# A change to a kernel

A Trainium2 kernel in raw Bass. Each change is traced through the code before it is run; then its result is given, and at the end why.

## The inputs

From the reference program:

~~~python
D_MODEL = 1024
BATCH = 1
SEQ = 512
DEPTH = 1
HEAD_DIM = 64
N_HEADS = 8
N_KV_HEADS = 2
GROUP = N_HEADS // N_KV_HEADS
WINDOW = 128
BLOCK = 128
ATTN_SCALE = HEAD_DIM ** -0.5
ATTN_WIDTH = N_HEADS * HEAD_DIM
KV_WIDTH = N_KV_HEADS * HEAD_DIM
CONV_GROUPS = 8
CONV_WIDTH = CONV_GROUPS * 64
CONV_K = 3
IN_WIDTH = ATTN_WIDTH + 2 * KV_WIDTH + 3 * CONV_WIDTH + 2 * D_MODEL
D_FF = 2816
FFN_CONV_K = 3
NORM_EPS = 1e-5
DEPTH_2 = 2
CHUNK = 64
MIX_WIDTH = D_MODEL
ATT_HEADS = 8
ATT_HEAD_DIM = 64
ATT_WIDTH = ATT_HEADS * ATT_HEAD_DIM
LEFT_CHUNKS = 8
BAND = (LEFT_CHUNKS + 1) * CHUNK
REL_CLIP = 256
RET_HEADS = 4
RET_HEAD_DIM = 128
RET_WIDTH = RET_HEADS * RET_HEAD_DIM
SPLIT_WIDTHS = (ATT_WIDTH, ATT_WIDTH, ATT_WIDTH, ATT_WIDTH,
                RET_WIDTH, RET_WIDTH, RET_WIDTH, RET_WIDTH)
IN_WIDTH_2 = sum(SPLIT_WIDTHS)
EPS = 1e-6
ROPE_BASE = 10000.0
NEG_INF = -1e30
_drawn_inputs = setup_inputs
def setup_inputs(seed=0):
    out = dict(first_inputs(seed))
    for name, value in second_inputs(seed + 1).items():
        if name != "x":
            out[name + "_2"] = value
    return out
def setup_inputs(seed=0):
    import zlib
    import numpy as np
    out = dict(_drawn_inputs(seed))
    spreads = {}
    factors = {'sinks': 7.599, 'ffn_norm': 2.922, 'rel_bias_2': 8.0, 'final_gain_2': 2.867}
    for name, (base, spread) in spreads.items():
        noise = np.random.default_rng([zlib.crc32(name.encode()), seed]).standard_normal(out[name].shape)
        drawn = base * np.exp(spread * noise) if base else spread * noise
        out[name] = __import__('jax').numpy.asarray(drawn.astype(out[name].dtype))
    for name, factor in factors.items():
        out[name] = (out[name] * factor).astype(out[name].dtype)
    return out
~~~

## The kernel

This version passes the check below. Parts that the changes do not touch are left out, as marked.

~~~python
import numpy as np
import concourse.bass as bass
from concourse import mybir
from contextlib import ExitStack
def block_then_hybrid_layers(
    nc, x, mix_norm, w_in, b_in, sinks, conv_w, w_attn_branch, w_conv_branch, w_out, ffn_norm, w_up,
    ffn_conv_w, w_down, final_norm, positions_2, norm_gain_2, w_in_2, w_out_2, rel_rev, final_gain_2,
    const_a, const_d, out,
):
    F32 = mybir.dt.float32
    F32R = mybir.dt.float32r
    I32 = mybir.dt.int32
    ALU = mybir.AluOpType
    ACT = mybir.ActivationFunctionType
    class Counter:
        def __init__(self, sem):
            self.sem, self.n = sem, 0
    class Line(Counter):
        def __init__(self, sem):
            super().__init__(sem)
            self.items, self.past = [], {}
        def put(self, ins, after, done, step):
# ... lines 23 to 27 left out
            self.past.update(need)
            if done is not None:
                done.n += step
            self.items.append(([(s.sem, v) for s, v in need.items()], ins, done, step))
            return (done, done.n) if done is not None else None
        def play(self, e):
            for waits, ins, done, step in self.items:
                for sem, val in waits:
                    e.wait_ge(sem, val)
                i = ins(e)
                if done is not None:
                    i.then_inc(done.sem, step)
    def flat(toks):
        if toks is None:
            return
        if isinstance(toks, tuple) and len(toks) == 2 and isinstance(toks[0], Counter):
            yield toks
            return
        for t in toks:
            yield from flat(t)
    ctx = ExitStack()
    with ctx:
        sem = lambda n: ctx.enter_context(nc.semaphore(n))
        PE, DV, AC, PO, SP = (Line(sem("s_" + n)) for n in ("pe", "dve", "act", "pool", "sp"))
        top = [(nc.sbuf_base + 31) // 32 * 32]
        limit = nc.sbuf_usable_end // 32 * 32
        def at(name, floats, off, dt=F32):
            assert off + 4 * floats <= limit, (name, off + 4 * floats, limit)
            return nc.alloc_sbuf_tensor_at(name, [128, floats], dt, offset=off)
        def sb(name, floats, dt=F32):
            off = top[0]
            top[0] += (4 * floats + 31) // 32 * 32
            return at(name, floats, off, dt)
        NRAW, NW = 5, 4
        RAW = sb("raw", NRAW * 1024)
        WHI = sb("whi", NW * 1024, F32R)
        WLO = sb("wlo", NW * 1024, F32R)
        H = sb("h", 4096)
        x0_off = top[0]
        X0H, X0L = sb("x0h", 4096, F32R), sb("x0l", 4096, F32R)
        x1_off = top[0]
        X1H, X1L = sb("x1h", 4096, F32R), sb("x1l", 4096, F32R)
        XTM = at("xtm", 4096, x1_off)
        RB = sb("rb", 512)
        CA = sb("ca", 456)
        ones_off = top[0]
        ONESR = sb("ones", 128, F32R)
        FOLD = at("fold", 128, ones_off)
        COLS = sb("cols", 288)
        STAT = sb("stat", 272)
        SMX = sb("smx", 64)
        ROT = sb("rot", 1024)
        DEC = sb("dec", 2048)
        TMP = sb("tmp", 3072)
        pool_off = top[0]
        def pool_plan(prefix, plan):
            off, got = pool_off, []
            for name, floats, dt in plan:
                got.append(at(prefix + name, floats, off, dt))
                off += (4 * floats + 31) // 32 * 32
            return got
        XMH, XML, PA, PTA, ZC, ROWS = pool_plan("a_", [
            ("xmh", 4096, F32R), ("xml", 4096, F32R), ("p", 1024, F32), ("pt", 2048, F32R),
            ("zc", 514 * 2 + 512 * 2, F32), ("rows", 384, F32)])
        RX = at("rx", 512, (pool_off + 4 * (4096 * 2 + 1024 + 2048 + 514 * 2 + 512 * 2 + 384) + 31) // 32 * 32)
        _, UB, CB = pool_plan("f_", [("sums", 2048, F32), ("u", 4 * 514, F32), ("c", 4 * 512, F32)])
        SETS, PB, PTB, S2, MB = pool_plan("b_", [
            ("sets", 8192, F32R), ("p", 2560, F32), ("pt", 2560, F32R),
            ("s2", 1024, F32), ("m", 1024, F32)])
        SUMS = at("sums", 1024, pool_off)
        SQ = at("sq", 1024, pool_off + 4 * 1024)
        NRM = at("nrm", 96, pool_off + 4 * 4096)
        RB2 = at("rb2", 512, x1_off + 4 * (4096 + 5 * 512))
        RC = at("rc", 512, x1_off + 4 * (4096 + 6 * 512))
        RS = at("rs", 512, x1_off + 4 * (4096 + 7 * 512))
        GAIN = at("gain", 1024, x0_off)
        OUTB = at("outb", 4096, x0_off + 4 * 4096)
        DIAG = at("diag", 1024, pool_off + 4 * 4608, F32R)
        YB = at("yb", 512, pool_off - 4 * 512)
        PS = [ctx.enter_context(nc.psum_tensor(f"ps{i}", [128, 512], F32)) for i in range(8)]
        bank_free = {i: [] for i in range(8)}
        def claim(bank):
            free, bank_free[bank] = bank_free[bank], None
            assert free is not None, bank
            return free
        ONES = ONESR[:, :].bitcast(F32)
        IDENT = CA[:, 0:128]
        MASKN = CA[:, 128:384]
        INVF = CA[:, 384:385]
        SGN = CA[:, 385:386]
        TWOPI = CA[:, 386:387]
        AHEAD = CA[:, 387:451]
        TURN = [part * 2.0 ** (-12 * i - 12) for i, part in enumerate((0x28B, 0xE60, 0xDB9, 0x391, 0x054))]
        def f32(ap):
            return ap.bitcast(F32)
        def act(o, i, func=ACT.Copy, scale=1.0, bias=None, accum=None, after=()):
            kw = {"scale": scale}
            if bias is not None:
                kw["bias"] = bias
            if accum is not None:
                kw["accum_out"] = accum
            return AC.put(lambda e: e.activation(o, i, func, **kw), after, AC, 1)
        def tt(o, a, b, op, after=(), on=DV):
            return on.put(lambda e: e.tensor_tensor(o, a, b, op), after, on, 1)
        def stt(o, a, s, b, op0, op1, after=()):
            return DV.put(lambda e: e.scalar_tensor_tensor(o, a, s, b, op0, op1), after, DV, 1)
        def ts(o, a, s1, s2, op0, op1=None, after=(), on=DV):
            if op1 is None:
                return on.put(lambda e: e.tensor_scalar(o, a, s1, None, op0), after, on, 1)
            return on.put(lambda e: e.tensor_scalar(o, a, s1, s2, op0, op1), after, on, 1)
        def copy(o, a, after=(), on=DV):
            return on.put(lambda e: e.tensor_copy(o, a), after, on, 1)
        def ttr(o, a, b, op0, op1, init, accum, after=()):
            return DV.put(lambda e: e.tensor_tensor_reduce(o, a, b, 1.0, init, op0, op1, accum), after, DV, 1)
        def blocks(o, i, after=()):
            return DV.put(lambda e: e.transpose(o, i), after, DV, 1)
        def add_up(o, i, after=()):
            return DV.put(lambda e: e.tensor_reduce(o, i, mybir.AxisListType.X, ALU.add), after, DV, 1)
        def memset(o, v, after=(), on=PO):
            return on.put(lambda e: e.memset(o, v), after, on, 1)
        def mm(o, l, r, start, stop, after=(), mark=False):
            return PE.put(lambda e: e.matmul(o, l, r, start=start, stop=stop), after, PE if mark else None, 1)
        def tr(o, i, ident, after=(), mark=False):
            return PE.put(lambda e: e.transpose(o, i, ident), after, PE if mark else None, 1)
        def dma(o, i, done, after=()):
            return SP.put(lambda e: e.dma_start(o, i), after, done, 16)
        agenda, step_no, n_prod = {}, [0], [0]
        def later(n, work):
            agenda.setdefault(step_no[0] + n, []).append(work)
        def begin(work):
            n = next(work, None)
            if n is not None:
                later(n, work)
        def step():
            step_no[0] += 1
            for work in agenda.pop(step_no[0], []):
                begin(work)
        def hook():
            n_prod[0] += 1
            if n_prod[0] % 8 == 0:
                step()
        def at_once(work):
            for _ in work:
                pass
        def halves_later(hi, lo, src, after, free=()):
            th = act(hi, src, after=[after, free])
            yield 1
            return th, tt(lo, src, f32(hi), ALU.subtract, after=[after, th, free])
        class Slots:
            def __init__(self, aps):
                self.aps, self.free, self.i = aps, [[] for _ in aps], -1
            def take(self):
                self.i += 1
                k = self.i % len(self.aps)
                free, self.free[k] = self.free[k], None
                assert free is not None
                return k, self.aps[k], free
        def cols(n, used=[0]):
            used[0] += n
            assert used[0] <= 272
            return STAT[:, used[0] - n:used[0]]
        plan = []
        def kview(w):
            return w.rearrange("(k p) c -> p k c", p=128)
        def plan_fm(w, m, k0=0, nk=8, on_pool=False):
            plan.append(([(0, nk, kview(w)[:, k0:k0 + nk, 128 * m:128 * m + 128])], nk, 128, on_pool))
        def plan_tm(w, k0, c0, nk, n):
            plan.append(([(0, nk, kview(w)[:, k0:k0 + nk, c0:c0 + n])], nk, n, False))
        raw_sems = [Counter(sem(f"s_raw{i}")) for i in range(NRAW)]
        class Stream:
            def __init__(self):
                self.n_dma = self.n_split = self.n_take = 0
                self.raw, self.lo_read, self.hi, self.lo, self.done = {}, {}, {}, {}, {}
            def load(self):
                i = self.n_dma
                if i >= len(plan):
                    return
                self.n_dma += 1
                parts, nk, nc_, _ = plan[i]
                base = 1024 * (i % NRAW)
                for k0, k1, src in parts:
                    dst = RAW[:, base + k0 * nc_:base + k1 * nc_].rearrange("p (k c) -> p k c", c=nc_)
                    self.raw[i] = dma(dst, src, raw_sems[i % NRAW], after=self.lo_read.get(i - NRAW, ()))
            def split(self):
                i = self.n_split
                if i >= len(plan):
                    return
                self.n_split += 1
                parts, nk, nc_, on_pool = plan[i]
                n = nk * nc_
                raw = RAW[:, 1024 * (i % NRAW):1024 * (i % NRAW) + n]
                hi = WHI[:, 1024 * (i % NW):1024 * (i % NW) + n]
                lo = WLO[:, 1024 * (i % NW):1024 * (i % NW) + n]
                free = self.done.get(i - NW, ())
                self.hi[i] = act(hi, raw, after=[self.raw[i], free])
                yield 1
                self.lo[i] = tt(lo, raw, f32(hi), ALU.subtract, after=[self.raw[i], free, self.hi[i]],
                                on=PO if on_pool else DV)
                self.lo_read[i] = self.lo[i]
                self.load()
            def take(self):
                i = self.n_take
                self.n_take += 1
                nk, nc_ = plan[i][1:3]
                b = 1024 * (i % NW)
                v = lambda t: t[:, b:b + nk * nc_].rearrange("p (k c) -> p k c", c=nc_)
                return i, v(WHI), v(WLO)
        W = Stream()
        def product(w, bank, ks, start, stop, last=False, by_k=False):
            i, wh, wl = w
            o = PS[bank][:, :]
# ... lines 239 to 253 left out
            def __init__(self, hi, lo):
                self.hi = hi[:, :].rearrange("p (k c) -> p k c", c=512)
                self.lo = lo[:, :].rearrange("p (k c) -> p k c", c=512)
                self.th, self.tl = {}, {}
            def ks(self, a, b, w0=0):
                return [(w0 + k - a, self, k) for k in range(a, b)]
# ... lines 260 to 262 left out
        T = Slots([TMP[:, 512 * i:512 * i + 512] for i in range(5)])
        def tiles(a):
            return a.rearrange("p (t c) -> p t c", c=128)
        def rsqrt_of(src, n, scale, eps, after, on=DV, c=None):
# ... lines 267 to 284 left out
        def make_diag(r, after):
            c = cols(8)
            rh, rl = c[:, 0:4], c[:, 4:8]
            t = copy(rh.bitcast(F32R), r, after=after)
            t = tt(rl, r, rh, ALU.subtract, after=t)
            for i, part in enumerate((rh, rl)):
                d = tiles(DIAG[:, 512 * i:512 * i + 512])
                t = tt(d, IDENT.unsqueeze(1).broadcast_to([128, 4, 128]), part.unsqueeze(2).broadcast_to([128, 4, 128]),
                       ALU.mult, after=[t, diag_free])
            return t
        def spread_rows(dst, tdiag, bank, free=()):
            mm(PS[bank][:, :], ONESR[:, :], DIAG[:, 0:512], True, False, after=[tdiag, t_ones, claim(bank)])
            tp = mm(PS[bank][:, :], ONESR[:, :], DIAG[:, 512:1024], False, True, mark=True)
            diag_free[:] = [tp]
            ta = act(dst, PS[bank][:, :], after=[tp, free])
            bank_free[bank] = [ta]
            return ta
        def token_sums(n, bank):
            turned = blocks(SQ[:, 0:512 * n], SUMS[:, 0:512 * n], after=[sums_tok[i] for i in range(n)])
            part = SUMS[:, 0:16 * n]
            t = add_up(part, SQ[:, 0:512 * n].rearrange("p (j b) -> p j b", b=32), after=turned)
            yield
            o = PS[bank][:, 0:16 * n]
            yield o, mm(o, FOLD[:, :], part, True, True, after=[t, va["fold"], claim(bank)], mark=True)
        def spread(dst, r, after):
            return blocks(dst.rearrange("p (j b) -> p j b", b=32), r.unsqueeze(2).broadcast_to([128, 16, 32]), after)
        def by_token(r, after):
            o = cols(4)
            for i in range(4):
                t = act(o[32 * i:32 * i + 32, :], r[32 * i:32 * i + 32, i::4], after=after)
            return o, t
        d_x = [Counter(sem(f"s_x{t}")) for t in range(4)]
        d_c = Counter(sem("s_c"))
        d_id = Counter(sem("s_id"))
        d_mix = Counter(sem("s_mix"))
        d_rows = Counter(sem("s_rows"))
        d_snk = Counter(sem("s_snk"))
        d_pos = Counter(sem("s_pos"))
        d_dec = Counter(sem("s_dec"))
        d_m = [Counter(sem(f"s_m{i}")) for i in range(2)]
        d_gain = Counter(sem("s_gain"))
        d_out = Counter(sem("s_out"))
        win, wab, wcb, wo, wup, wdn = w_in[0], w_attn_branch[0], w_conv_branch[0], w_out[0], w_up[0], w_down[0]
        for m in [4, 5, 0, 1, 2, 3]:
            plan_fm(win, m)
        for j in range(4):
            for m in (14 + j, 10 + j, 6 + j):
                plan_fm(win, m, on_pool=m % 2 == 0)
        for m in range(9):
            if m < 8:
                plan_fm(win, 18 + m)
                plan_fm(win, 26 + m)
            if m:
                c = slice(128 * (m - 1), 128 * m)
                plan.append(([(0, 4, kview(wab)[:, :, c]), (4, 8, kview(wcb)[:, :, c])], 8, 128, False))
        for m in range(8):
            plan_fm(wo, m)
        PARTS = [(0, 6), (6, 14), (14, 22)]
# ... lines 343 to 348 left out
        for l in range(2):
# ... lines 350 to 353 left out
            for m in order:
                if m == "v":
                    c0 = next(v_cols)
                    plan_tm(wi2, 0, c0, 4, 256)
                    plan_tm(wi2, 4, c0, 4, 256)
                else:
                    plan_fm(wi2, m)
# ... lines 361 to 363 left out
            else:
                for half in range(2):
                    for k0 in range(0, 8, 2):
                        plan_tm(wo2, k0, 512 * half, 2, 512)
        x2 = x[0].rearrange("(t p) c -> p t c", p=128)
        xt = XTM[:, :].rearrange("p (t c) -> p t c", c=1024)
        rows = [ROWS[:, 0:128], ROWS[:, 128:256], ROWS[:, 256:384]]
        t_ones = memset(ONES[:, :], 1.0)
        t_mix = dma(rows[0][0:8, :], mix_norm[0].rearrange("(a b) -> a b", b=128), d_mix)
        t_id = dma(CA[:, 0:128], const_a[:, 0:128], d_id)
        t_x = []
        for c in range(4):
            t_x.append(dma(xt[:, :, 256 * c:256 * c + 256], x2[:, :, 256 * c:256 * c + 256], d_x[c]))
            if c == 0:
                W.load()
        W.load()
        r0 = 0
        for vec, n in ((b_in, 34), (ffn_norm, 8), (final_norm, 8), (norm_gain_2, 16), (conv_w[0], 12)):
            vec = vec if len(vec.shape) == 1 else vec.rearrange("a b -> (a b)")
            t_rows = dma(rows[1][r0:r0 + n, :], vec.rearrange("(a b) -> a b", b=128), d_rows)
            r0 += n
        fc = ffn_conv_w[0].rearrange("a b -> (a b)").rearrange("(a b) -> a b", b=128)
        t_rows = dma(rows[1][r0:r0 + 4, :], fc[128:132, :], d_rows)
        t_rows = dma(rows[2], fc[0:128, :], d_rows)
        W.load()
        t_snk = dma(COLS[:, 264:272], bass.AP(tensor=sinks.tensor, offset=sinks.offset, ap=[[0, 128], [1, 8]]), d_snk)
        t_c = dma(CA[:, 128:451], const_a[:, 128:451], d_c)
        for _ in range(NRAW - 3):
            W.load()
        act(COLS[:, 280:281], ONES[:, 0:1], after=t_ones)
        MIX = lambda k: COLS[:, k:k + 1]
        BCOL = lambda m: COLS[:, 8 + m:9 + m]
        FFN = lambda k: COLS[:, 42 + k:43 + k]
        FIN = lambda k: COLS[:, 50 + k:51 + k]
        NG2 = lambda k: COLS[:, 66 + k:67 + k]
        CONV = lambda k, j: COLS[:, 74 + 4 * k + j:75 + 4 * k + j]
        QB = lambda j: COLS[:, 218 + j:219 + j]
        HB = lambda j: COLS[:, 222 + j:223 + j]
        FG = lambda k: COLS[:, 238 + k:239 + k]
        SINK, NSINK = COLS[:, 264:272], COLS[:, 272:280]
        def FCONV(k, f):
            i = 44 * k + f
            i = 90 + i if i < 128 else 86 + i - 128
            return COLS[:, i:i + 1]
        for _ in range(9):
            mm(PS[7][:, 0:128], ONES[:, :], ONES[:, :], True, True, after=t_ones)
        tv = tr(PS[0][:, 0:8], rows[0][0:8, :], IDENT[0:8, 0:8], after=[t_mix, t_id], mark=True)
        t_mix = copy(COLS[:, 0:8], PS[0][:, 0:8], after=tv)
        bank_free[0] = [t_mix]
        def vectors_to_columns():
            free = claim(7)
            for i, n, c0 in ((1, 82, 8), (2, 128, 90)):
                tv = tr(PS[7][:, c0:c0 + n], rows[i][0:n, :], IDENT[0:n, 0:n], after=[t_rows, t_id, free], mark=True)
            t = copy(COLS[:, 8:218], PS[7][:, 8:218], after=tv)
            bank_free[7] = [t]
            t = ts(COLS[:, 218:222], COLS[:, 8:12], -0.125, None, ALU.mult, after=t)
# ... lines 420 to 431 left out
            def rest():
                h_tok[k] = act(Hk(k), PS[bank][:, :], after=[X0.tl[k]])
                bank_free[bank] = [X0.tl[k], h_tok[k]]
# ... lines 435 to 461 left out
        rb = {}
        class Banks:
            def __init__(self, ids):
                self.ids, self.i = ids, -1
            def next(self):
                self.i += 1
                return self.ids[self.i % len(self.ids)]
        def scaled(bank, tok):
            k, t, free = T.take()
            a = tt(t, PS[bank][:, :], RB[:, :], ALU.mult, after=[tok, rb["rb"], free])
            bank_free[bank] = [a]
            return k, t, a
        def proj(evac):
            bank = banks.next()
            tok = product(W.take(), bank, X0.ks(0, 8), True, True, last=True)
            begin(evac(bank, tok))
            begin(W.split())
        def first_tiles(evacs, between, done=(), wait=0):
            toks = list(done)
            for i, work in enumerate(between):
                if i >= len(done):
                    b = banks.next()
                    toks.append((b, product(W.take(), b, X0.ks(0, 8), True, True, last=True, by_k=not toks)))
                begin(W.split())
                work()
            for (b, t), ev in zip(toks, evacs):
                if wait:
                    later(wait, ev(b, t))
                else:
                    begin(ev(b, t))
        def backwards(a):
            return tiles(a)[:, :, ::-1]
        def rows_of(e):
            return slice(64 * e, 64 * e + 64), slice(64 - 64 * e, 128 - 64 * e)
        QS = [X1H[:, 512 * h:512 * h + 512] for h in range(8)]
        KH = [X1L[:, 512 * g:512 * g + 512] for g in range(2)]
        KL = [X1L[:, 1024 + 512 * g:1536 + 512 * g] for g in range(2)]
        VV = X1L[:, 2048:3072].rearrange("p (g b c) -> p g b c", g=2, c=128)
# ... lines 500 to 535 left out
        def evac_k(bank, tok):
            k, t, a = scaled(bank, tok)
            yield 1
            qk_tok["k"] = yield from double_k(KH, KL, t, BCOL(4), [a, va["cols"]], t_xdead)
            T.free[k] = qk_tok["k"]
# ... lines 541 to 559 left out
        def evac_q(j):
            def go(bank, tok):
                k, t, free = T.take()
                a = stt(t, PS[bank][:, :], -0.125, RB[:, :], ALU.mult, ALU.mult, after=[tok, rb["rb"], free])
                bank_free[bank] = [a]
                yield 1
                toks = yield from stack_q(QS[2 * j:2 * j + 2], t, QB(j), [a, va["cols"]], t_xdead)
                qk_tok[2 * j], qk_tok[2 * j + 1] = toks
                T.free[k] = toks
            return go
# ... lines 570 to 654 left out
        def conv_taps(c, z, w, after, free):
            t1 = act(c, z[:, 2:514], scale=w[2], after=[after, free])
            yield 1
            t2 = stt(c, z[:, 1:513], w[1], c, ALU.mult, ALU.add, after=[after, t1])
            return [t1, stt(c, z[:, 0:512], w[0], c, ALU.mult, ALU.add, after=t2)]
        def evac_cx(j):
            def go(bank, tok):
                k, t, a = scaled(bank, tok)
                yield 1
                kz, z, free = zs.take()
                conv["z"] = kz, z, act(z[:, 2:514], t, ACT.Identity, bias=BCOL(14 + j), after=[a, free])
                T.free[k] = [conv["z"][2]]
            return go
# ... lines 668 to 679 left out
        def evac_cb(j):
            def go(bank, tok):
                k, t, a = scaled(bank, tok)
                kc, c, tc = conv["c"]
                a = stt(t, t, BCOL(6 + j), c, ALU.add, ALU.mult, after=[a, tc])
                ccs.free[kc] = [a]
                yield 1
                XM.th[4 + j], XM.tl[4 + j] = yield from halves_later(XM.hi[:, 4 + j, :], XM.lo[:, 4 + j, :], t, a)
                T.free[k] = [XM.th[4 + j], XM.tl[4 + j]]
            return go
        va = {}
        def norm_a():
            va["cols"] = vectors_to_columns()
            r, t = rsqrt_of(ss, 4, 1.0 / 1024, 1e-5, t_sq)
            va["diag"] = make_diag(r, t)
            for rest in rests.values():
                rest()
            begin(W.split())
        def spread_a():
            rb["rb"] = spread_rows(RB[:, :], va["diag"], 7)
            t = tt(FOLD[:, 0:32], IDENT[:, 0:32], IDENT[:, 32:64], ALU.add, after=rb["rb"])
            for i in (64, 96):
                t = tt(FOLD[:, 0:32], FOLD[:, 0:32], IDENT[:, i:i + 32], ALU.add, after=t)
            va["fold"] = [copy(FOLD[:, i:i + 32], FOLD[:, 0:32], after=t) for i in (32, 64, 96)]
        banks = Banks([3, 5, 1, 2, 0])
        first_tiles([evac_k, evac_v, evac_q(0)], [norm_a, lambda: None, spread_a], [(0, tok0)])
        banks = Banks([1, 2, 0])
        for j in range(1, 4):
            proj(evac_q(j))
            if j == 2:
                for i, (n, g) in enumerate((n, g) for n in range(4) for g in range(2)):
                    later(3 + 4 * i, unit_a(g, n))
        for j in range(4):
            for ev in (evac_cx, evac_cc, evac_cb):
                proj(ev(j))
        rot = {}
        def rotary_turns():
            R_ = [DEC[:, 0:512], DEC[:, 512:1024], DEC[:, 1024:1536], ROT[:, 512:1024],
                  DEC[:, 1536:2048], TMP[:, 2560:3072], RX[:, :], ROT[:, 0:512]]
            p = lambda o, a, s1, s2, op0, op1=None, after=(): ts(o, a, s1, s2, op0, op1, after=after, on=PO)
            b = lambda o, a, c, op, after=(): tt(o, a, c, op, after=after, on=PO)
            t_pos = dma(R_[0].bitcast(I32), bass.AP(tensor=positions_2.tensor, offset=positions_2.offset,
                                                     ap=[[0, 128], [1, 512]]), d_pos)
            t = copy(R_[1], R_[0].bitcast(I32), after=t_pos, on=PO)
            t = p(R_[0], R_[1], INVF, None, ALU.mult, after=[t, t_c])
            t = p(R_[1], R_[0], 4097.0, None, ALU.mult, after=t)
            t = b(R_[2], R_[1], R_[0], ALU.subtract, after=t)
            t = b(R_[1], R_[1], R_[2], ALU.subtract, after=t)
            t = b(R_[2], R_[0], R_[1], ALU.subtract, after=t)
            t = memset(R_[3], 0.0, after=t)
            magic = 12582912.0
            def whole(dst, tok):
                tok = p(R_[6], dst, magic, -magic, ALU.add, ALU.add, after=tok)
                return b(dst, dst, R_[6], ALU.subtract, after=tok)
            for a, n in ((R_[1], 5), (R_[2], 4)):
                for i in range(n):
                    t = p(R_[4], a, TURN[i], None, ALU.mult, after=t)
                    t = copy(R_[5].bitcast(I32), R_[4], after=t, on=PO)
                    t = copy(R_[6], R_[5].bitcast(I32), after=t, on=PO)
                    t = b(R_[4], R_[4], R_[6], ALU.subtract, after=t)
                    t = b(R_[3], R_[3], R_[4], ALU.add, after=t)
                    t = whole(R_[3], t)
            t = p(R_[7], R_[3], 0.25, None, ALU.add, after=t)
            rot["turns"] = whole(R_[7], t)
        def rotary_sines():
            c = act(ROT[:, 0:512], ROT[:, 0:512], ACT.Sin, scale=TWOPI, after=[rot["turns"], t_c])
            rot["tok"] = [c, act(ROT[:, 512:1024], ROT[:, 512:1024], ACT.Sin, scale=SGN, after=rot["turns"])]
        rotary_turns()
        ths = Slots([ZC[:, 512 * i:512 * i + 512] for i in range(4)])
        for f in ths.free:
            f.extend([conv["c"][2], ccs.free[1]])
        gates = []
        def evac_gate(j):
            def go(bank, tok):
                k, t, a = scaled(bank, tok)
                yield 1
                kk, th, free = ths.take()
                gates.append((kk, th, act(th, t, ACT.Tanh, scale=0.5, bias=HB(j), after=[a, free, ccs.free])))
                T.free[k] = [gates[-1][2]]
            return go
        def merge(m, ba, bc, tok_a, tok_c):
            (ka, tha, t_a), (kc, thc, t_cg) = gates.pop(0), gates.pop(0)
            k1, t1, f1 = T.take()
            k2, t2, f2 = T.take()
            u1 = stt(t1, tha, 1.0, PS[ba][:, :], ALU.add, ALU.mult, after=[tok_a, t_a, f1])
            u2 = stt(t2, thc, 1.0, PS[bc][:, :], ALU.add, ALU.mult, after=[tok_c, t_cg, f2])
            bank_free[ba], bank_free[bc] = [u1], [u2]
            ths.free[ka], ths.free[kc] = [u1], [u2]
            u3 = tt(t1, t1, t2, ALU.add, after=[u1, u2])
            T.free[k2] = [u3]
            yield 1
            X1.th[m], X1.tl[m] = yield from halves_later(X1.hi[:, m, :], X1.lo[:, m, :], t1, u3, att_done)
            T.free[k1] = [X1.th[m], X1.tl[m]]
        def merge_tile(m):
            ba, bc = banks.next(), banks.next()
            w = W.take()
            tok_a = product(w, ba, XM.ks(0, 4), True, True)
            tok_c = product(w, bc, XM.ks(4, 8, 4), True, True, last=True)
            begin(merge(m, ba, bc, tok_a, tok_c))
            begin(W.split())
# ... lines 780 to 830 left out
        def norm_steps(eps, n=1, wait=1, rb2_free=None):
            st = {}
            def go():
                sums = token_sums(n, 7)
                next(sums)
                yield wait
                o, tok = next(sums)
                r, t = rsqrt_of(o, 16 * n, 1.0 / 1024, eps, tok, c=NRM[:, 0:48 * n])
                bank_free[7] = [t]
                rb["rb"] = spread(RB[:, :], r[:, 16 * n - 16:16 * n], [t, rb["rb"]])
                if eps != 1e-5 or n == 2:
                    st["r"] = by_token(r[:, 16 * n - 16:16 * n], t)
                if n == 2:
                    t2 = spread(RB2[:, :], r[:, 0:16], t)
                    for k in range(8):
                        t = tt(Hk(k), Hk(k), RB2[:, :], ALU.mult, after=[t2, h_read[k]], on=PO)
                        h_tok[k] = ts(Hk(k), Hk(k), FIN(k), None, ALU.mult, after=t, on=PO)
                    rb2_free.append(t)
            return st, [lambda: begin(go()), lambda: None]
# ... lines 850 to 854 left out
        def evac_up(f, slot):
            def go(bank, tok):
# ... lines 857 to 863 left out
                if f < 22:
# ... lines 865 to 869 left out
                    T.free[kt] = [t2]
                    ff[f] = (kc, c, t2)
                else:
                    while f - 22 not in ff:
# ... lines 874 to 882 left out
        for pi, (a, b) in enumerate(PARTS):
# ... lines 884 to 886 left out
            if pi == 0:
                first_tiles(evs[:2], norm_steps(1e-5)[1])
                evs = evs[2:]
                rot["dec"] = dma(DEC[:, :], const_d, d_dec, after=rot["turns"])
            for ev in evs:
                proj(ev)
            lastp = pi == 2
            out_tiles(b - a, 1, FG if lastp else None, [None, FIN] if lastp else [], 3)
            down_done[0] = [W.done[W.n_take - 1]]
            if pi == 1:
                rotary_sines()
        sets = [SETS[:, 0:3072], SETS[:, 3072:6144]]
        qk_free = [[], []]
        s2s = Slots([S2[:, 0:512], S2[:, 512:1024]])
        pbs = Slots([PB[:, 0:1280], PB[:, 1280:2560]])
        ptbs = Slots([PTB[:, :]])
        ybs = Slots([YB[:, :]])
        ms = Slots([MB[:, 0:512], MB[:, 512:1024]])
        PO_T = [0, 128, 384, 768]
        PT_K = [0, 512, 1024, 896]
        def layer_b(l):
            nonlocal banks
            tok_k, tok_q, tok_v, tok_s2, bias_of = {}, {}, {}, {}, {}
            X1.th.clear()
            X1.tl.clear()
            slot_free, q_read, v_read = {s: [] for s in range(4, 8)}, {}, {}
            banks = Banks([0, 1, 2])
            def load_bias(i):
                k, o, free = ms.take()
                src = bass.AP(tensor=rel_rev.tensor, offset=rel_rev.offset + (8 * l + i) * 640, ap=[[1, 128], [1, 512]])
                t = dma(o, src, d_m[k], after=free)
                a = ts(o[:, 0:448], o[:, 0:448], -1.0, None, ALU.mult, after=t, on=PO)
                bias_of[i] = k, o, [a, tt(o[:, 448:512], AHEAD, o[:, 448:512], ALU.subtract, after=[t, t_c], on=PO)]
            load_bias(0)
            load_bias(1)
            st, steps = norm_steps(1e-5, 2, 3, slot_free[5]) if l == 0 else norm_steps(1e-6)
            def views(s):
                z = sets[s % 2]
                f = lambda a, n: z[:, a:a + n]
                if s < 4:
                    return {"kh": [f(0, 512), f(512, 512)], "kl": [f(1024, 512), f(1536, 512)],
                            "q": [f(2048, 512), f(2560, 512)]}
                return {"kh": f(0, 512), "kl": f(512, 512), "qh": f(1024, 512), "ql": f(1536, 512)}
            def v_at(j, t):
                if j == 3:
                    z = SETS[:, 0:6144].rearrange("p (s c) -> p s c", c=3072)
                    return z[:, :, 2048 + 256 * t:2304 + 256 * t]
                z = X1H[:, 2048:4096] if j == 1 else SETS[:, 6144:8192]
                return z[:, 512 * t:512 * t + 512].rearrange("p (s c) -> p s c", c=256)
            def ev_k(s):
                def go(bank, tok):
                    k, t, a = scaled(bank, tok)
                    yield 1
                    v = views(s)
                    tok_k[s] = yield from double_k(v["kh"], v["kl"], t, None, a, qk_free[s % 2])
                    T.free[k] = tok_k[s]
                return go
            def ev_q(s):
                def go(bank, tok):
                    k, t, free = T.take()
                    a = stt(backwards(t), tiles(PS[bank][:, :]), -0.125, tiles(RB[:, :]), ALU.mult, ALU.mult,
                            after=[tok, rb["rb"], free])
                    bank_free[bank] = [a]
                    yield 1
                    tok_q[s] = yield from stack_q(views(s)["q"], t, None, a, qk_free[s % 2])
                    T.free[k] = tok_q[s]
                return go
# ... lines 954 to 1023 left out
            def head(i, rest=2):
# ... lines 1025 to 1027 left out
                def score(t, o, free):
                    qs = v["q"][e][:, 128 * t:128 * t + 128]
                    n = 128 * (t + 1)
                    mm(o, qs, v["kh"][e][:, 0:n], True, False, after=[tok_k[s][e], tok_q[s][e], free])
                    return mm(o, qs, v["kl"][e][:, 0:n], False, True, mark=True)
                outs = {3: PS[3][:, :], 0: PS[4][:, 0:128], 2: PS[4][:, 128:512], 1: PS[3][:, 0:256]}
                tp3 = score(3, outs[3], claim(3))
                free = claim(4)
                score(0, outs[0], free)
                tp2 = score(2, outs[2], free)
                yield 1
                km, bias, t_bias = bias_of[i]
                ks, sm, sfree = smx.take()
                mn, rs, rd = (sm[:, 4 * j:4 * j + 4] for j in range(3))
                kp, pb, pfree = pbs.take()
                p = {t: pb[:, PO_T[t]:PO_T[t] + 128 * (t + 1)] for t in range(4)}
                def biased(t, tp):
                    return ttr(p[t], outs[t], bias[:, 512 - 128 * (t + 1):512], ALU.add, ALU.min, 3e38, mn[:, t:t + 1],
                               after=[tp, t_bias, pfree, sfree])
                def soft(t, tok):
                    return act(p[t], p[t], ACT.Exp, scale=-1.0, bias=mn[:, t:t + 1], accum=rs[:, t:t + 1], after=tok)
                tm = {3: biased(3, tp3)}
                bank_free[3] = [tm[3]]
                tm[0], tm[2] = biased(0, tp2), biased(2, tp2)
                bank_free[4] = [tm[2]]
                yield 1
                tp1 = score(1, outs[1], claim(3))
                if e == 1:
                    qk_free[s % 2] = q_read[s] = [tp1]
                for t in (3, 0, 2):
                    te = soft(t, tm[t])
                yield 1
                tm[1] = biased(1, tp1)
                bank_free[3] = [tm[1]]
                ms.free[km] = [tm[1]]
                if i < 6:
                    load_bias(i + 2)
                yield 1
                te = soft(1, tm[1])
                yield 1
                t_rd = DV.put(lambda g: g.reciprocal(rd, rs), te, DV, 1)
                t_p = {t: act(p[t], p[t], scale=rd[:, t:t + 1], after=t_rd) for t in range(4)}
                smx.free[ks] = [t_p[3]]
                yield rest
                def turn(kt, bank, c0, free):
                    for t in range(kt, 4):
                        tp = tr(PS[bank][:, c0 + 128 * (t - kt):c0 + 128 * (t - kt) + 128],
                                p[t][:, 128 * kt:128 * kt + 128], IDENT, after=[t_p[t], free], mark=t == 3)
                    return tp
                t0 = turn(0, 5, 0, claim(5))
                free = claim(6)
                turn(1, 6, 0, free)
                t1 = turn(3, 6, 384, free)
                yield 1
                _, pt, tfree = ptbs.take()
                hi, lo = pt[:, 0:1280], pt[:, 1280:2560]
                th = [act(hi[:, 512 * j:512 * j + 512], PS[5 + j][:, :], after=[(t0, t1)[j], tfree]) for j in range(2)]
                yield 1
                tl = [tt(lo[:, 512 * j:512 * j + 512], PS[5 + j][:, :], f32(hi[:, 512 * j:512 * j + 512]),
                         ALU.subtract, after=[th[j], tfree]) for j in range(2)]
                bank_free[5], bank_free[6] = [tl[0]], [tl[1]]
                yield 1
                tp = turn(2, 5, 0, claim(5))
                pbs.free[kp] = [tp]
                yield 1
                th.append(act(hi[:, 1024:1280], PS[5][:, 0:256], after=tp))
                yield 1
                tl.append(tt(lo[:, 1024:1280], PS[5][:, 0:256], f32(hi[:, 1024:1280]), ALU.subtract, after=th[2]))
                bank_free[5] = [tl[2]]
                yield 1
                o, free = PS[7], claim(7)
                for kt in range(4):
                    n = 512 - 128 * kt
                    vk = v_at(s // 2, kt)[:, s % 2, 128 * e:128 * e + 128]
                    mm(o[:, 128 * kt:512], vk, hi[:, PT_K[kt]:PT_K[kt] + n], kt == 0, False, after=[tok_v[s // 2], th, free])
                    tp = mm(o[:, 128 * kt:512], vk, lo[:, PT_K[kt]:PT_K[kt] + n], False, kt == 3, after=tl, mark=kt == 3)
                ptbs.free[0] = [tp]
                if e == 1:
                    v_read[s] = [tp]
                    if s in (2, 3):
                        for free in slot_free.values():
                            free.append(tp)
                yield 1
                k, t, free = T.take()
                t1 = act(t[r, :], o[q, :], after=[tp, free])
                yield 1
                if e == 0:
                    _, _, yfree = ybs.take()
                    y_half[s] = yfree
                else:
                    yfree = y_half[s]
                t2 = tt(backwards(YB[r, :]), tiles(o[r, :]), tiles(t[r, :]), ALU.add, after=[t1, yfree])
                bank_free[7] = [t2]
                T.free[k] = [t2]
                if e == 1:
                    k3, s2, ts2 = tok_s2[s]
                    k, t, free = T.take()
                    t3 = tt(t, YB[:, :], s2, ALU.mult, after=[t2, ts2, free])
                    ybs.free[0] = [t3]
                    s2s.free[k3] = [t3]
                    yield 1
                    X1.th[s], X1.tl[s] = yield from halves_later(X1.hi[:, s, :], X1.lo[:, s, :], t, t3)
                    T.free[k] = [X1.th[s], X1.tl[s]]
            y_half, rk_tok, rq_tok = {}, {}, {}
            def ret(i):
                s = 4 + i
                v = views(s)
                def score(kt, bank, c0, free):
                    n = 512 - 128 * kt
                    o = PS[bank][:, c0:c0 + n]
                    kk, q = slice(128 * kt, 128 * kt + 128), slice(128 * kt, 512)
                    mm(o, v["kh"][:, kk], v["qh"][:, q], True, False, after=[rk_tok[s], rq_tok[s], free])
                    mm(o, v["kh"][:, kk], v["ql"][:, q], False, False)
                    return o, mm(o, v["kl"][:, kk], v["qh"][:, q], False, True, mark=True)
                def decay(kt, o, tp):
                    a0, n = PT_K[kt], 512 - 128 * kt
                    return tt(pb[:, a0:a0 + n], o, DEC[:, 512 * i:512 * i + n], ALU.mult, after=[tp, rot["dec"], pfree])
                o0, tp0 = score(0, 3, 0, claim(3))
                free = claim(4)
                o1, _ = score(1, 4, 0, free)
                o3, tp3 = score(3, 4, 384, free)
                yield 1
                kp, pb, pfree = pbs.take()
                t0 = decay(0, o0, tp0)
                bank_free[3] = [t0]
                t1 = decay(1, o1, tp3)
                t3 = decay(3, o3, tp3)
# ... lines 1155 to 1215 left out
            def h_turn(k):
                free = claim(6)
                for t in range(4):
                    tp = tr(PS[6][:, 128 * t:128 * t + 128], H[:, 512 * k + 128 * t:512 * k + 128 * t + 128], IDENT,
                            after=[h_tok[k], free], mark=t == 3)
                yield 1
                h_tok[k] = act(Hk(k), PS[6][:, :], after=[tp, h_read[k]])
                bank_free[6] = [h_tok[k]]
# ... lines 1224 to 1262 left out
        def out_half(t, bank, tok):
# ... lines 1264 to 1270 left out
            o_tok[t] = b
        def out_mm(bank, t, k, kk, w, start, stop, mark, a=0, b=512):
            i, wh, wl = w
            xh, xl = X1.hi[:, k, 128 * t:128 * t + 128], X1.lo[:, k, 128 * t:128 * t + 128]
# ... lines 1275 to 1341 left out
        with nc.Block() as block:
            @block.sync
            def _(e):
                SP.play(e)
                e.wait_ge(t_done[0].sem, t_done[1])
            @block.scalar
            def _(e):
                AC.play(e)
            @block.vector
            def _(e):
                DV.play(e)
            @block.gpsimd
            def _(e):
                PO.play(e)
            @block.tensor
            def _(e):
                PE.play(e)
_INS = ["x", "mix_norm", "w_in", "b_in", "sinks", "conv_w", "w_attn_branch", "w_conv_branch", "w_out", "ffn_norm",
        "w_up", "ffn_conv_w", "w_down", "final_norm", "positions_2", "norm_gain_2", "w_in_2", "w_out_2",
        "rel_bias_2", "final_gain_2"]
def _constants():
# ... lines 1363 to 1368 left out
    a[:, 384] = np.tile(freq, 2)
# ... lines 1370 to 1376 left out
def kernel(**inputs):
# ... lines 1378 to 1381 left out
    def give(name, a):
        arrays[f"in_{name}_dram"] = a
        args.append(nc.dram_tensor(f"in_{name}_dram", a.shape, mybir.dt.from_np(a.dtype), kind="ExternalInput").ap())
# ... lines 1385 to 1393 left out
    args.append(nc.dram_tensor("out_0_dram", (1, 512, 1024), mybir.dt.float32, kind="ExternalOutput").ap())
# ... lines 1395 to 1398 left out
~~~

## The check

Each version is built for the chip and then run in the instruction-level simulator with its race detector on. The run must end, and the outputs must be finite and agree with the reference within bounds. A version can fail by a data race, a semaphore race, a deadlock, NaN or inf, wrong values, a read of memory that it has not written, or a refusal by the build. The simulator fills memory that was never written with NaN and refuses most reads of bytes that still belong to an earlier tile.

## Change 1, to the kernel above

~~~diff
--- before.py
+++ after.py
@@ -58,7 +58,7 @@
             off = top[0]
             top[0] += (4 * floats + 31) // 32 * 32
             return at(name, floats, off, dt)
-        NRAW, NW = 5, 4
+        NRAW, NW = 3, 4
         RAW = sb("raw", NRAW * 1024)
         WHI = sb("whi", NW * 1024, F32R)
         WLO = sb("wlo", NW * 1024, F32R)
@@ -69,7 +69,7 @@
         X1H, X1L = sb("x1h", 4096, F32R), sb("x1l", 4096, F32R)
         XTM = at("xtm", 4096, x1_off)
         RB = sb("rb", 512)
-        CA = sb("ca", 456)
+        CA = sb("ca", 200)
         ones_off = top[0]
         ONESR = sb("ones", 128, F32R)
         FOLD = at("fold", 128, ones_off)
@@ -86,14 +86,15 @@
                 got.append(at(prefix + name, floats, off, dt))
                 off += (4 * floats + 31) // 32 * 32
             return got
-        XMH, XML, PA, PTA, ZC, ROWS = pool_plan("a_", [
+        XMH, XML, PA, PTA, ZC, ROWS, RX, MASK = pool_plan("a_", [
             ("xmh", 4096, F32R), ("xml", 4096, F32R), ("p", 1024, F32), ("pt", 2048, F32R),
-            ("zc", 514 * 2 + 512 * 2, F32), ("rows", 384, F32)])
-        RX = at("rx", 512, (pool_off + 4 * (4096 * 2 + 1024 + 2048 + 514 * 2 + 512 * 2 + 384) + 31) // 32 * 32)
+            ("zc", 514 * 2 + 512 * 2, F32), ("rows", 384, F32),
+            ("rx", 512, F32), ("mask", 256, F32)])
         _, UB, CB = pool_plan("f_", [("sums", 2048, F32), ("u", 4 * 514, F32), ("c", 4 * 512, F32)])
-        SETS, PB, PTB, S2, MB = pool_plan("b_", [
+        SETS, PB, PTB, S2, MB, PD, PX = pool_plan("b_", [
             ("sets", 8192, F32R), ("p", 2560, F32), ("pt", 2560, F32R),
-            ("s2", 1024, F32), ("m", 1024, F32)])
+            ("s2", 1024, F32), ("m", 512, F32), ("pd", 1280, F32), ("px", 1280, F32)])
+        MB2 = at("mb2", 512, x1_off + 4 * (4096 + 4 * 512))
         SUMS = at("sums", 1024, pool_off)
         SQ = at("sq", 1024, pool_off + 4 * 1024)
         NRM = at("nrm", 96, pool_off + 4 * 4096)
@@ -112,11 +113,11 @@
             return free
         ONES = ONESR[:, :].bitcast(F32)
         IDENT = CA[:, 0:128]
-        MASKN = CA[:, 128:384]
-        INVF = CA[:, 384:385]
-        SGN = CA[:, 385:386]
-        TWOPI = CA[:, 386:387]
-        AHEAD = CA[:, 387:451]
+        MASKN = MASK[:, :]
+        INVF = CA[:, 128:129]
+        SGN = CA[:, 129:130]
+        TWOPI = CA[:, 130:131]
+        AHEAD = CA[:, 131:195]
         TURN = [part * 2.0 ** (-12 * i - 12) for i, part in enumerate((0x28B, 0xE60, 0xDB9, 0x391, 0x054))]
         def f32(ap):
             return ap.bitcast(F32)
@@ -323,6 +324,7 @@
         d_dec = Counter(sem("s_dec"))
         d_m = [Counter(sem(f"s_m{i}")) for i in range(2)]
         d_gain = Counter(sem("s_gain"))
+        d_px = Counter(sem("s_px"))
         d_out = Counter(sem("s_out"))
         win, wab, wcb, wo, wup, wdn = w_in[0], w_attn_branch[0], w_conv_branch[0], w_out[0], w_up[0], w_down[0]
         for m in [4, 5, 0, 1, 2, 3]:
@@ -387,7 +389,8 @@
         t_rows = dma(rows[2], fc[0:128, :], d_rows)
         W.load()
         t_snk = dma(COLS[:, 264:272], bass.AP(tensor=sinks.tensor, offset=sinks.offset, ap=[[0, 128], [1, 8]]), d_snk)
-        t_c = dma(CA[:, 128:451], const_a[:, 128:451], d_c)
+        dma(MASKN, const_a[:, 128:384], d_c)
+        t_c = dma(CA[:, 128:195], const_a[:, 384:451], d_c)
         for _ in range(NRAW - 3):
             W.load()
         act(COLS[:, 280:281], ONES[:, 0:1], after=t_ones)
@@ -697,10 +700,6 @@
             begin(W.split())
         def spread_a():
             rb["rb"] = spread_rows(RB[:, :], va["diag"], 7)
-            t = tt(FOLD[:, 0:32], IDENT[:, 0:32], IDENT[:, 32:64], ALU.add, after=rb["rb"])
-            for i in (64, 96):
-                t = tt(FOLD[:, 0:32], FOLD[:, 0:32], IDENT[:, i:i + 32], ALU.add, after=t)
-            va["fold"] = [copy(FOLD[:, i:i + 32], FOLD[:, 0:32], after=t) for i in (32, 64, 96)]
         banks = Banks([3, 5, 1, 2, 0])
         first_tiles([evac_k, evac_v, evac_q(0)], [norm_a, lambda: None, spread_a], [(0, tok0)])
         banks = Banks([1, 2, 0])
@@ -744,6 +743,10 @@
         def rotary_sines():
             c = act(ROT[:, 0:512], ROT[:, 0:512], ACT.Sin, scale=TWOPI, after=[rot["turns"], t_c])
             rot["tok"] = [c, act(ROT[:, 512:1024], ROT[:, 512:1024], ACT.Sin, scale=SGN, after=rot["turns"])]
+        t = tt(FOLD[:, 0:32], IDENT[:, 0:32], IDENT[:, 32:64], ALU.add, after=rb["rb"])
+        for i in (64, 96):
+            t = tt(FOLD[:, 0:32], FOLD[:, 0:32], IDENT[:, i:i + 32], ALU.add, after=t)
+        va["fold"] = [copy(FOLD[:, i:i + 32], FOLD[:, 0:32], after=t) for i in (32, 64, 96)]
         rotary_turns()
         ths = Slots([ZC[:, 512 * i:512 * i + 512] for i in range(4)])
         for f in ths.free:
@@ -901,9 +904,11 @@
         pbs = Slots([PB[:, 0:1280], PB[:, 1280:2560]])
         ptbs = Slots([PTB[:, :]])
         ybs = Slots([YB[:, :]])
-        ms = Slots([MB[:, 0:512], MB[:, 512:1024]])
+        ms = Slots([MB[:, :], MB2[:, :]])
         PO_T = [0, 128, 384, 768]
         PT_K = [0, 512, 1024, 896]
+        AT_K = [0, 4, 7, 9]
+        pd_free, px_free = [[]], [[]]
         def layer_b(l):
             nonlocal banks
             tok_k, tok_q, tok_v, tok_s2, bias_of = {}, {}, {}, {}, {}
@@ -917,6 +922,7 @@
                 t = dma(o, src, d_m[k], after=free)
                 a = ts(o[:, 0:448], o[:, 0:448], -1.0, None, ALU.mult, after=t, on=PO)
                 bias_of[i] = k, o, [a, tt(o[:, 448:512], AHEAD, o[:, 448:512], ALU.subtract, after=[t, t_c], on=PO)]
+            ms.free[1] = [ms.free[1], W.done[W.n_take - 1]]
             load_bias(0)
             load_bias(1)
             st, steps = norm_steps(1e-5, 2, 3, slot_free[5]) if l == 0 else norm_steps(1e-6)
@@ -1060,6 +1066,8 @@
                 tm[1] = biased(1, tp1)
                 bank_free[3] = [tm[1]]
                 ms.free[km] = [tm[1]]
+                if km == 1:
+                    slot_free[4].append(tm[1])
                 if i < 6:
                     load_bias(i + 2)
                 yield 1
@@ -1069,38 +1077,32 @@
                 t_p = {t: act(p[t], p[t], scale=rd[:, t:t + 1], after=t_rd) for t in range(4)}
                 smx.free[ks] = [t_p[3]]
                 yield rest
-                def turn(kt, bank, c0, free):
-                    for t in range(kt, 4):
-                        tp = tr(PS[bank][:, c0 + 128 * (t - kt):c0 + 128 * (t - kt) + 128],
-                                p[t][:, 128 * kt:128 * kt + 128], IDENT, after=[t_p[t], free], mark=t == 3)
-                    return tp
-                t0 = turn(0, 5, 0, claim(5))
-                free = claim(6)
-                turn(1, 6, 0, free)
-                t1 = turn(3, 6, 384, free)
-                yield 1
+                pd = PD[:, :].rearrange("p (i x c) -> p x i c", i=4, c=32)
+                for t, k0, k1, x0, x1, dx in ((0, 0, 1, 0, 1, 1), (1, 0, 2, 1, 5, 3), (2, 0, 2, 2, 6, 3), (2, 2, 3, 7, 8, 1),
+                                              (3, 0, 2, 3, 7, 3), (3, 2, 4, 8, 10, 1)):
+                    tb = blocks(pd[:, x0:x1:dx, :, :], p[t][:, 128 * k0:128 * k1].rearrange("p (k i c) -> p k i c", i=4, c=32),
+                                after=[t_p[t], pd_free[0]])
+                pbs.free[kp] = [tb]
+                for j in range(4):
+                    for d in range(4):
+                        t_px = dma(PX[32 * d:32 * d + 32, 320 * j:320 * j + 320], PD[32 * j:32 * j + 32, 320 * d:320 * d + 320],
+                                   d_px, after=[tb, px_free[0]])
+                pd_free[0] = [t_px]
+                yield 3
                 _, pt, tfree = ptbs.take()
                 hi, lo = pt[:, 0:1280], pt[:, 1280:2560]
-                th = [act(hi[:, 512 * j:512 * j + 512], PS[5 + j][:, :], after=[(t0, t1)[j], tfree]) for j in range(2)]
-                yield 1
-                tl = [tt(lo[:, 512 * j:512 * j + 512], PS[5 + j][:, :], f32(hi[:, 512 * j:512 * j + 512]),
-                         ALU.subtract, after=[th[j], tfree]) for j in range(2)]
-                bank_free[5], bank_free[6] = [tl[0]], [tl[1]]
-                yield 1
-                tp = turn(2, 5, 0, claim(5))
-                pbs.free[kp] = [tp]
-                yield 1
-                th.append(act(hi[:, 1024:1280], PS[5][:, 0:256], after=tp))
-                yield 1
-                tl.append(tt(lo[:, 1024:1280], PS[5][:, 0:256], f32(hi[:, 1024:1280]), ALU.subtract, after=th[2]))
-                bank_free[5] = [tl[2]]
-                yield 1
+                th = act(hi, PX[:, :], after=[t_px, tfree])
+                yield 1
+                tl = tt(lo, PX[:, :], f32(hi), ALU.subtract, after=[t_px, th, tfree])
+                px_free[0] = [th, tl]
+                yield 2
                 o, free = PS[7], claim(7)
+                by_q = lambda a, x0, x1: a.rearrange("p (q x) -> p q x", q=4)[:, :, 32 * x0:32 * x1]
                 for kt in range(4):
-                    n = 512 - 128 * kt
                     vk = v_at(s // 2, kt)[:, s % 2, 128 * e:128 * e + 128]
-                    mm(o[:, 128 * kt:512], vk, hi[:, PT_K[kt]:PT_K[kt] + n], kt == 0, False, after=[tok_v[s // 2], th, free])
-                    tp = mm(o[:, 128 * kt:512], vk, lo[:, PT_K[kt]:PT_K[kt] + n], False, kt == 3, after=tl, mark=kt == 3)
+                    x0, x1 = AT_K[kt], AT_K[kt] + 4 - kt
+                    mm(by_q(o[:, :], kt, 4), vk, by_q(hi, x0, x1), kt == 0, False, after=[tok_v[s // 2], th, free])
+                    tp = mm(by_q(o[:, :], kt, 4), vk, by_q(lo, x0, x1), False, kt == 3, after=tl, mark=kt == 3)
                 ptbs.free[0] = [tp]
                 if e == 1:
                     v_read[s] = [tp]
@@ -1116,7 +1118,9 @@
                     y_half[s] = yfree
                 else:
                     yfree = y_half[s]
-                t2 = tt(backwards(YB[r, :]), tiles(o[r, :]), tiles(t[r, :]), ALU.add, after=[t1, yfree])
+                q4 = lambda a: a.rearrange("p (q t c) -> p q t c", q=4, t=4)
+                y = YB[r, :].rearrange("p (t q c) -> p q t c", q=4, t=4)[:, ::-1, :, ::-1]
+                t2 = tt(y, q4(o[r, :]), q4(t[r, :]), ALU.add, after=[t1, yfree])
                 bank_free[7] = [t2]
                 T.free[k] = [t2]
                 if e == 1:
~~~

### Trace

1. The hunks in order.
   - `NRAW` 5→3: RAW shrinks and `range(NRAW - 3)` becomes empty.
   - `CA` 456→200 floats.
   - The a_ plan gains `rx` and `mask`. The b_ plan halves `m` and adds `PD` and `PX`. `MB2` goes into X1L block 4.
   - The constants are re-indexed.
   - New semaphore `s_px`.
   - `t_c` becomes two DMAs on `d_c`.
   - The FOLD build moves from `spread_a` to just before `rotary_turns()`.
   - `ms` slot 1 becomes MB2, with an added wait and a `slot_free[4]` entry. New `AT_K`, `pd_free` and `px_free`.
   - In `head`, the PE transposes through banks 5 and 6 become DVE block transposes plus 16 DMAs. The PV matmuls use strided views, and the final add un-permutes.

2. Space. RAW loses 2·4096 = 8192 B and CA loses 1024 B, so `pool_off` falls by 9216. The b_ plan goes from 15360 to 17408 floats, up 8192 B. The a_ plan is 14468 floats, which is smaller. The top is therefore 1024 B lower than before, and the `at` assertion holds.

3. Does `NRAW = 3` lose a load? Three `W.load()` calls are printed before the empty loop, so raw 0, 1 and 2 are loaded. Each `split` emits lo[i], sets `lo_read[i]` and then calls `self.load()` for i+3, which waits on lo[i]; lo[i] itself waits on hi[i]. Slot reuse is ordered. `self.raw[i]` must exist when split i begins, so lo[i-3] must have been emitted. `norm_a` starts one split directly after another. With NW = 4 and only product 0 taken, these can be at most splits 3 and 4, needing lo[0] and lo[1]. The startup splits are partly left out; nothing printed contradicts the order.

4. Constants. `CA[:, 128:195]` receives `const_a[:, 384:451]`, 67 columns: INVF 128, SGN 129, TWOPI 130, AHEAD 131:195. MASK takes 128:384, 256 columns. Both DMAs add 16 to `d_c`, and `t_c` is the second token, value 32. A wait for 32 needs both to land in full.

5. Does MASK collide? In pool bytes, rows end at 54816, rx is 54816–56864 and mask is 56864–57888. In the b_ plan s2 is 53248–57344 and m starts at 57344, so `load_bias(0)` overwrites mask bytes with an empty `ms.free[0]`. That DMA is on SP, and before it SP issued the weight loads of the FFN, each waiting on `lo_read` tokens. Those DVE counts lie after the attention whose mask reads feed the merge. The chain reaches every mask reader, so this closes. The s2 writers run behind layer B products on the same chain.

6. FOLD shares `ones_off` with ONESR. Its new place is emitted after the q and conv projections, with `after=rb["rb"]`, still the token from `spread_rows`. That ACT token follows the marked second ONESR matmul on PE, and the earlier ACT read of ONES precedes it in a strict FIFO queue. The printed reader, `token_sums`, waits on `va["fold"]` and comes later, in `norm_steps`. Ordered.

7. MB2 is X1L block 4. Its first DMA per layer waits on `W.done[W.n_take - 1]`, the last product's PE token; matmuls complete in program order, so earlier X1 reads are finished. Inside the layer, reloads wait on `ms.free[1] = [tm[1]]`. Slots alternate, so odd heads use MB2, the last being head 7. `slot_free[4]` receives `tm[1]`. Head 7 (s = 3, e = 1) also appends its PV token to every `slot_free` list, because V of j = 1 occupies X1H blocks 4–7. The X1[4] writer in `ret` is left out, but those lists are its guard. RB2, RC and RS are blocks 5, 6 and 7, disjoint.

8. Block transposes. With PD viewed as `(i x c)`, i=4, x=10, c=32, a block writes PD[32j+c', 320i+32x+q'] = p[t][32j+q', 128k+32i+c']. Pair positions:
   - t0 → 0
   - t1 → 1, 4
   - t2 → 2, 5 and 7
   - t3 → 3, 6 and 8, 9

   `AT_K = [0, 4, 7, 9]` wants k0 at 0..3, k1 at 4..6, k2 at 7, 8 and k3 at 9. All ten match and none is missing. Each operand has three free dims and fp32 in SBUF; the Trainium skill allows a 32×32 VectorE transpose SBUF to SBUF and describes a 4-D operand layout.

9. DMAs. j, d = 0, 0 copies PD[0:32, 0:320]. The middle one 2, 1 fills PX[32:64, 640:960] from PD[64:96, 320:640]. The last, 3, 3, fills PX[96:128, 960:1280]. All of PX is written, with PX[32d+c', 320j+32x+q'] = p[t][32j+q', 128k+32d+c']. Sixteen increments of 16 make 256 per head, and `t_px` waits for the total. Could the next head's increments satisfy it early? Its DMAs wait on its `tb`, whose transposes wait on `pd_free = [t_px]`, so the previous count is already complete. The Trainium skill warns about intermediate counts on shared DMA semaphores; this wait is always on the full batch.

10. Could head i+1 take `px_free` before head i sets it? It is set four steps after the DMAs (3 + 1). The old `ptbs` slot was taken one step after the transposes and freed five later, with an assertion on early reuse, so the unchanged schedule spaces these points by at least five steps. The `after` list then holds th and tl of head i. Every token refers to something already emitted, so SP waiting on DVE creates no cycle.

11. PV matmul. `by_q(hi, x0, x1)` for kt=0 is [128,4,128], all 512 columns, so start covers the bank and every column. For kt=1 it is [128,4,96] from x 4..6 onto columns 32..127 of each 128, which are t = 1..3. For kt=3 it is [128,4,32] from x 9. Input and output counts agree. The output column is 128j+32t+q'. PE takes hi and lo written as F32R by ACT and DVE, with th and tl awaited. Yields total 3+1+2 = 6, as in the old path, so bank 7 keeps its timing. Banks 5 and 6 are neither claimed nor released here, so other claims find them free.

12. Final add. `y[q,t,c]` addresses YB at 128t + 32(3−q) + 31−c = 128t + 127 − (32q+c), the old reversal. `q4(o)` and `q4(t)` read 128q+32t+c. Three free dims fit tensor_tensor's 3-D patterns, and only o is in PSUM.

13. Removed waits: p was released by PE reads and is now released by `tb`, the last DVE reader of all four tiles. PTB is still released by the PV token. Local rebinding of t, j, k, x0 and x1 leaves e, s, q and r intact.

14. No fault is found. The riskiest access is the bias DMA into MB2 inside X1L, closed by the `W.done` wait, with `slot_free[4]` and the V token behind it. Residual risk is the builder's acceptance of the multi-dim block transpose and the unseen startup splits. The forecast is a pass.

Verdict before the run: it passes the check (chance of passing: 77 in 100).

### Result

The version passed the check. It also gave the right result on a Trainium2 chip.

## Why change 1 passed

A near version failed with a data race:

~~~text
RaceCondition: Single-core race (core 0)
WRITE(mb2_86) without proper synchronization with prior op READ(x1l_56) which is PE instruction #2972, but this WRITE is only synchronized with PE instructions through #2959. The current op is SDMA packets on HWDGE queue of SP (qSPDynamicHW) engines 0,1,2,3,4,5,6,7,8,9,10,11,12,13,14,15 (#151 on engine 0).
Prior Instruction I-9481 :  PE Matmult out=[dt.float32@ps5_set:[[512, 128], [1, 512]]] in=[dt.float32r@x1l_56_set+2048:[[4096, 128], [1, 512]], dt.float32r@whi_50_set+1536:[[4096, 128], [1, 128]]] start_tensor_calc=False stop_tensor_calc=False tile_size=(128, 128) tile_position=(0, 0) 
[cut]
~~~

From that version to this one:

~~~diff
--- before.py
+++ after.py
@@ -923,4 +923,5 @@
                 a = ts(o[:, 0:448], o[:, 0:448], -1.0, None, ALU.mult, after=t, on=PO)
                 bias_of[i] = k, o, [a, tt(o[:, 448:512], AHEAD, o[:, 448:512], ALU.subtract, after=[t, t_c], on=PO)]
+            ms.free[1] = [ms.free[1], W.done[W.n_take - 1]]
             load_bias(0)
             load_bias(1)
@@ -1066,4 +1067,6 @@
                 bank_free[3] = [tm[1]]
                 ms.free[km] = [tm[1]]
+                if km == 1:
+                    slot_free[4].append(tm[1])
                 if i < 6:
                     load_bias(i + 2)
~~~

The weakest place is the first bias load of a layer into `MB2`. `MB2 = at("mb2", 512, x1_off + 4 * (4096 + 4 * 512))` lies on X1L elements 2048 to 2559, block 4, which the preceding products may still be reading as their moving operand. A slot's own history does not cover those reads: `ms.free[1]` starts empty, and later holds only a `tm[1]` that comes before the layer's output products.

The line `ms.free[1] = [ms.free[1], W.done[W.n_take - 1]]` adds the PE token of the last product taken. The Trainium skill states that matmuls complete in program order, so this one token covers the earlier X1L reads. The deciding rule, that a DMA that overwrites a buffer must be ordered after the buffer's last reader, is shown by the message.

The near version lacks that line. Its message names the write to `mb2_86` and the PE read of `x1l_56_set+2048`, 512 wide: the same block. The write was ordered only through PE #2959, while the reader was #2972, 13 later. Which layer it was is not named; likely the first. The message does not exercise the `slot_free[4].append(tm[1])` line; whether it is needed alone was not run.

The trace in hindsight. The forecast was right. Step 7 decided it: it placed `MB2` on X1L block 4 and named the `W.done` wait, and step 14 ranked that access as the riskiest, which the near version's race confirms. Recounted: 9216 B saved against 8192 B added, mask at 56864–57888, 256 semaphore counts per head, ten block positions, six steps to bank 7.

Step 3 (startup splits), step 5 (mask readers in `unit_a`), step 7 (the `ret` writer) and step 10 (spacing of heads) rested partly on left-out lines. The result settles the doubts in step 14: the builder took the multi-dimensional block transpose, the startup splits ran without a reported race, and the chip gave the right result.

To carry over. When a new DMA target is laid over a matmul operand's bytes, check that its first write in each layer waits on the last PE read of that operand, since the slot's own free list knows only the slot's own readers.
